# A change to a kernel

A Trainium2 kernel in Tile for eight cores. Each change is traced through the code before it is run; then its result is given, and at the end why.

## The inputs

From the reference program:

~~~python
D_MODEL = 1024
BATCH = 1
SEQ = 128
DEPTH = 1
DEC_BATCH = 1
DEC_SEQ = 1024
PAST_LEN = 128
GRID_W = 64
HEAD_DIM = 64
ATTN_WIDTH = D_MODEL // 2
N_HEADS = ATTN_WIDTH // HEAD_DIM
N_KV_HEADS = max(N_HEADS // 4, 1)
Q_PER_KV = N_HEADS // N_KV_HEADS
KV_WIDTH = N_KV_HEADS * HEAD_DIM
CONV_WIDTH = D_MODEL - ATTN_WIDTH
CONV_K = 3
WINDOW = 128
BLOCK = 128
ROPE_BASE = 10000.0
AXIS_DIM = HEAD_DIM // 2
N_FREQ = AXIS_DIM // 2
N_GROUPS = 4
EXPERTS_PER_GROUP = 8
N_EXPERTS = N_GROUPS * EXPERTS_PER_GROUP
TOP_K = 2
D_EXPERT = D_MODEL // 4
IN_WIDTH = ATTN_WIDTH + 2 * KV_WIDTH + 3 * CONV_WIDTH
EPS = 1e-6
NEG = -1e30
SCALE = HEAD_DIM ** -0.5
kernel_name = "hybrid_swa_shortconv_hmoe_diffusion_step"
_drawn_inputs = setup_float32
def setup_float32(seed: int = 0) -> dict:
    key = jax.random.key(0)
    ks = jax.random.split(key, 32)
    f32 = jnp.float32
    def nrm(k, shape, scale):
        return jax.random.normal(k, shape, f32) * scale
    L, D = DEPTH, D_MODEL
    return {
        "x_prompt": nrm(ks[0], (BATCH, SEQ, D), 1.0),
        "x_sample": nrm(ks[1], (DEC_BATCH, DEC_SEQ, D), 1.0),
        "cache_k": nrm(ks[2], (DEC_BATCH, DEPTH, PAST_LEN, N_KV_HEADS, HEAD_DIM), 1.0),
        "cache_v": nrm(ks[3], (DEC_BATCH, DEPTH, PAST_LEN, N_KV_HEADS, HEAD_DIM), 1.0),
        "c": nrm(ks[4], (DEC_BATCH, D), 1.0),
        "c_ctx": nrm(ks[5], (D,), 1.0),
        "w_mod": nrm(ks[6], (L, D, 6 * D), 0.5 * D ** -0.5),
        "b_mod": nrm(ks[7], (L, 6 * D), 0.02),
        "norm1_g": 1.0 + nrm(ks[8], (L, D), 0.02),
        "w_in": nrm(ks[9], (L, D, IN_WIDTH), D ** -0.5),
        "conv_w": nrm(ks[10], (L, CONV_K, CONV_WIDTH), CONV_K ** -0.5),
        "conv_b": nrm(ks[11], (L, CONV_WIDTH), 0.02),
        "sink": nrm(ks[12], (L, N_HEADS), 0.5),
        "attn_out_g": 1.0 + nrm(ks[13], (L, ATTN_WIDTH), 0.02),
        "conv_out_g": 1.0 + nrm(ks[14], (L, CONV_WIDTH), 0.02),
        "w_o": nrm(ks[15], (L, ATTN_WIDTH + CONV_WIDTH, D), (ATTN_WIDTH + CONV_WIDTH) ** -0.5),
        "norm2_g": 1.0 + nrm(ks[16], (L, D), 0.02),
        "w_coarse": nrm(ks[17], (L, D, N_GROUPS), D ** -0.5),
        "b_coarse": nrm(ks[18], (L, N_GROUPS), 0.01),
        "w_fine": nrm(ks[19], (L, D, N_EXPERTS), D ** -0.5),
        "b_fine": nrm(ks[20], (L, N_EXPERTS), 0.01),
        "w_gate": nrm(ks[21], (L, N_EXPERTS, D, D_EXPERT), D ** -0.5),
        "w_up": nrm(ks[22], (L, N_EXPERTS, D, D_EXPERT), D ** -0.5),
        "w_down": nrm(ks[23], (L, N_EXPERTS, D_EXPERT, D), D_EXPERT ** -0.5),
        "final_g": 1.0 + nrm(ks[24], (D,), 0.02),
    }
def setup_float32(seed=0):
    import zlib
    import numpy as np
    out = dict(_drawn_inputs(seed))
    spreads = {}
    factors = {'norm1_g': 3.063,
     'conv_b': 8.0,
     'sink': 64.0,
     'attn_out_g': 8.0,
     'conv_out_g': 5.815,
     'norm2_g': 3.738,
     'b_coarse': 6.193,
     'b_fine': 8.0,
     'final_g': 8.106,
     'cache_k': 8.0,
     'cache_v': 8.0}
    for name, (base, spread) in spreads.items():
        noise = np.random.default_rng([zlib.crc32(name.encode()), seed]).standard_normal(out[name].shape)
        drawn = base * np.exp(spread * noise) if base else spread * noise
        out[name] = __import__('jax').numpy.asarray(drawn.astype(out[name].dtype))
    for name, factor in factors.items():
        out[name] = (out[name] * factor).astype(out[name].dtype)
    return out
def setup_inputs():
    return {k: jnp.asarray(v).astype(jnp.bfloat16) for k, v in setup_float32(0).items()}
~~~

## The kernel

This version passes the check below. Parts that the changes do not touch are left out, as marked.

~~~python
from contextlib import ExitStack
import numpy as np
import ml_dtypes
import concourse.bass as bass
from concourse import mybir
BF = mybir.dt.bfloat16
F32 = mybir.dt.float32
ALU = mybir.AluOpType
ACT = mybir.ActivationFunctionType
AXX = mybir.AxisListType.X
AX = ("core_a", "core_b", "hbm")
RG = [list(range(8))]
D = 1024
SCALE = 64 ** -0.5
NEG = -1e30
EPS = 1e-6
W = 28
LNEXP = "natural_log_exp_and_others"
def input_shard_spec():
    return {}
def _consts():
    c = {}
    bf = ml_dtypes.bfloat16
    c["ident"] = np.eye(128, dtype=np.float32)
    c["identb"] = np.eye(128).astype(bf)
    inv = (10000.0 ** (-np.arange(16, dtype=np.float32) / 16)).astype(np.float32)
    t = np.arange(1024)
    ang = np.zeros((64, 1024), np.float32)
    rows = (t // 64).astype(np.float32)
    cols = (t % 64).astype(np.float32)
    for d in range(64):
        f = inv[d % 16]
        ang[d] = (rows if d < 32 else cols) * f
    C = np.cos(ang).astype(np.float32)
    S = np.sin(ang).astype(np.float32)
    for d in range(64):
        if (d % 32) < 16:
            S[d] = -S[d]
    C = np.concatenate([C, C], 0).reshape(128, 8, 128)
    S = np.concatenate([S, S], 0).reshape(128, 8, 128)
    c["rope"] = np.stack([C, S], 2).transpose(1, 0, 2, 3).reshape(8 * 128, 256).copy()
    mq = np.zeros((8, 128, 512), np.float32)
    q = np.arange(128)[:, None]
    j = np.arange(128)[None, :]
    for b in range(8):
        mq[b, :, 0:128] = np.where((j <= q) if b < 7 else False, 0, NEG)
        mq[b, :, 128:256] = np.where((j >= q) if b > 0 else False, 0, NEG)
    mt = np.stack([mq[:, :, 0:128].transpose(0, 2, 1), mq[:, :, 128:256].transpose(0, 2, 1)], 2)
    c["maskq"] = mq.reshape(8 * 128, 512).astype(bf)
    c["maskt"] = mt.reshape(8 * 128, 256).astype(bf)
    em = np.ones((8, 148), np.float32)
    em[0, 0] = 0
    em[7, 129] = 0
    em[0, 130] = 0
    em[7, 147] = 0
    c["edge"] = np.repeat(em[:, None, :], 128, 1).reshape(8 * 128, 148).copy()
    oh = np.zeros((128, 8), np.float32)
    for p in range(128):
        oh[p, p // 16] = 1
    c["hsel"] = oh
    sel = np.zeros((32, 32, 128), np.float32)
    for e in range(32):
        sel[e, e, :] = 1
    c["gsel"] = sel.reshape(32, 32 * 128).astype(bf)
    c["utri"] = np.triu(np.ones((72, 72)), 1).astype(bf)
    cs = np.zeros((2, 144), np.float32)
    cs[0, 0:128] = 1
    cs[1, 128:144] = 1
    c["csel"] = cs.astype(bf)
    c["iw"] = np.repeat(np.arange(1, W + 1)[None, :], 128, 0).astype(bf)
    return c
def kernel(tc, ins, outs):
    nc = tc.nc
    V, A, G, T, SY = nc.vector, nc.scalar, nc.gpsimd, nc.tensor, nc.sync
    cst = {k: nc.inline_tensor(v, name="cst_" + k) for k, v in _consts().items()}
    pid = nc.partition_id()
    with tc.sbuf_pool(name="sb", bufs=1) as sb, ExitStack() as early0, ExitStack() as early, \
            tc.psum_pool(name="ps", bufs=5) as ps, nc.allow_low_precision(reason="hi/lo splits"):
        def bank(dt=F32):
            n = 512 if dt == F32 else 1024
            return ps.tile([128, n], dt, name="bank", tag="bank")
        def cbank(dt=F32):
            n = 512 if dt == F32 else 1024
            return ps.tile([128, n], dt, name="cbank", tag="cv", bufs=3)
        big = early0.enter_context(tc.sbuf_pool(name="big", bufs=1))
        ea = early.enter_context(tc.sbuf_pool(name="ea", bufs=1))
        wk = early.enter_context(tc.sbuf_pool(name="wk", bufs=2))
        def slot(i, name):
            return big.tile([128, 6144], BF, name=name, tag="big%d" % i)
        def cload(name, shape, dt, src=None, eng=SY):
            t_ = (ea if name in ("maskq", "maskt", "edge") else sb).tile(shape, dt, name=name)
            eng.dma_start(out=t_[:], in_=src if src is not None else cst[name][:, :])
            return t_
        def vrows(t_, eng, names):
            r = 0
            for nm, n in names:
                ap = ins[nm]
                while len(ap.shape) > 1:
                    ap = ap[0] if ap.shape[0] == 1 else ap.flatten()
                eng.dma_start(out=t_[r:r + n, :], in_=ap.rearrange("(r p) -> r p", p=128))
                r += n
        A.preload_act_table_set(LNEXP)
        identb = sb.tile([128, 128], BF, name="identb")
        Vc = ea.tile([16, 128], BF, name="Vc")
        vrows(Vc, SY, (("c", 8), ("c_ctx", 8)))
        SY.dma_start(out=identb[:], in_=cst["identb"][:, :])
        wmt = slot(0, "wm")
        wm1 = wmt[:, 0:2048].rearrange("p (k n) -> p k n", k=8)
        wm2 = wmt[:, 2048:6144].rearrange("p (k n) -> p k n", k=8)
        wmsrc = ins["w_mod"][0].rearrange("(k p) n -> p k n", p=128)
        SY.dma_start(out=wm1, in_=wmsrc[:, :, bass.ds(pid * 256, 256)])
        xs, xp = ins["x_sample"][0], ins["x_prompt"][0]
        xt = ea.tile([128, D], BF, name="xt")
        xx = ea.tile([20, D], BF, name="xx")
        SY.dma_start(out=xt[:], in_=xs[bass.ds(pid * 128, 128), :])
        SY.dma_start(out=xx[0:1], in_=xs[bass.ds(((pid + 1) % 8) * 128, 1), :])
        SY.dma_start(out=xx[1:2], in_=xp[bass.ds((pid * 16 + 127) % 128, 1), :])
        SY.dma_start(out=xx[2:18], in_=xp[bass.ds(pid * 16, 16), :])
        SY.dma_start(out=xx[18:19], in_=xp[bass.ds((pid * 16 + 16) % 128, 1), :])
        SY.dma_start(out=xx[19:20], in_=xs[bass.ds(((pid + 7) % 8) * 128 + 127, 1), :])
        ident = cload("ident", [128, 128], F32)
        Vt = ea.tile([96, 128], BF, name="Vt")
        vrows(Vt, SY, (("b_mod", 48), ("norm1_g", 8), ("norm2_g", 8), ("final_g", 8), ("attn_out_g", 4),
                       ("conv_out_g", 4), ("conv_w", 12), ("conv_b", 4)))
        onesb = sb.tile([128, 128], BF, name="onesb")
        V.memset(onesb[:], 1.0)
        onesf = sb.tile([128, 128], F32, name="onesf")
        V.memset(onesf[:], 1.0)
        epsc = sb.tile([128, 1], F32, name="epsc")
        V.memset(epsc[:], EPS)
        negh = sb.tile([128, 8], F32, name="negh")
        V.memset(negh[:], -0.5)
        def rsq(t_):
            G.tensor_tensor(t_[:], t_[:], negh[0:t_.shape[0], 0:t_.shape[1]], ALU.pow)
        def rsqw(out, ss, n):
            A.activation(out, ss, ACT.Ln, bias=epsc[0:out.shape[0], :], scale=1.0 / n)
            A.activation(out, out, ACT.Exp, scale=-0.5)
        vps = bank(BF)
        T.transpose(vps[:, 0:16], Vc[:, :], identb[0:16, 0:16])
        cT = sb.tile([128, 16], F32, name="cT")
        V.tensor_copy(cT[:], vps[:, 0:16])
        th = sb.tile([128, 16], F32, name="th")
        A.activation(th[:], cT[:], ACT.Exp, scale=-1.0)
        V.tensor_scalar(th[:], th[:], 1.0, None, ALU.add)
        V.reciprocal(th[:], th[:])
        sl = sb.tile([128, 16], F32, name="sl")
        V.tensor_tensor(sl[:], th[:], cT[:], ALU.mult)
        slr = sb.tile([128, 8, 4], BF, name="slr")
        slv = sl[:].rearrange("p (c k) -> p k c", c=2)
        V.tensor_copy(slr[:, :, 0:2], slv)
        V.tensor_tensor(slr[:, :, 2:4], slv, slr[:, :, 0:2], ALU.subtract)
        def modpart(name, wm_, nj, dep=None):
            mps = bank()
            for j in range(nj):
                for k in range(8):
                    mm_ = T.matmul(mps[:, 4 * j:4 * j + 4], wm_[:, k, 128 * j:128 * j + 128], slr[:, k, :], start=k == 0, stop=k == 7)
                    if dep is not None:
                        after(mm_, dep)
            mm1 = sb.tile([128, nj, 4], F32, name=name + "a")
            V.tensor_copy(mm1[:], mps[:, 0:4 * nj].rearrange("p (j c) -> p j c", c=4))
            mmy = sb.tile([128, 2 * nj], F32, name=name + "b")
            V.tensor_tensor(mmy[:].rearrange("p (j c) -> p j c", c=2), mm1[:, :, 0:2], mm1[:, :, 2:4], ALU.add)
            return mmy
        mmy = modpart("m1", wm1, 2)
        mal1 = sb.tile([128, 8, 4], F32, name="mal1")
        mal2 = sb.tile([128, 8, 8], F32, name="mal2")
        gate = sb.tile([1, 1], F32, name="gate")
        kd = nc.dram_tensor("kd", [1024, 256], BF)
        vd = nc.dram_tensor("vd", [1024, 260], BF)
        kpa = ea.tile([128, 8, 32], BF, name="kpa")
        vpa = ea.tile([128, 388], BF, name="vpa")
        ccs = ExitStack()
        cc = ccs.enter_context(tc.collective(replica_groups=RG, shared_outs=[mal1[:], mal2[:], kpa[:], vpa[:], kd[:, :], vd[:, :]], sems=6))
        inc = cc.remote_dma_broadcast_einops(mal1[:], mmy[:], remote_sem=cc.sems[0], repeat="R p f -> S p R f")
        gi = G.tensor_copy(gate[:], mmy[0:1, 0:1])
        cc.wait_inc(cc.sems[0], inc, acquire=[mal1[:]])
        def after(ins_, on, sync=False):
            tc.add_manual_dep(ins_.ins, on.ins.name, mybir.DependencyInfo(
                mybir.DependencyClass.Sync if sync else mybir.DependencyClass.NoSync, mybir.DependencyReason.DATA))
            return ins_
        def gated(ins_):
            return after(ins_, gi, True)
        wsrc = ins["w_in"][0].rearrange("(k p) n -> p k n", p=128)
        winA = slot(1, "winA").rearrange("p (k n) -> p k n", k=8)
        winB = slot(2, "winB").rearrange("p (k n) -> p k n", k=8)
        winC = slot(3, "winC").rearrange("p (k n) -> p k n", k=8)
        SY.dma_start(out=winA[:, :, 512:768], in_=wsrc[:, :, 512:768])
        gated(SY.dma_start(out=winA[:, :, 0:512], in_=wsrc[:, :, 0:512]))
        rope = ea.tile([128, 256], F32, name="rope")
        gated(SY.dma_start(out=rope[:], in_=cst["rope"][bass.ds(pid * 128, 128), :]))
        ckt = ea.tile([128, 128], BF, name="ckt")
        cvt = ea.tile([128, 128], BF, name="cvt")
        SY.dma_start(out=ckt[:], in_=ins["cache_k"][0, 0].rearrange("s k d -> s (k d)"))
        SY.dma_start(out=cvt[:], in_=ins["cache_v"][0, 0].rearrange("s k d -> s (k d)"))
        sinkb = sb.tile([128, 8], BF, name="sinkb")
        SY.dma_start(out=sinkb[:], in_=ins["sink"][0:1, :].to_broadcast([128, 8]))
        maskq = cload("maskq", [128, 512], BF, cst["maskq"][bass.ds(pid * 128, 128), :])
        maskt = cload("maskt", [128, 256], BF, cst["maskt"][bass.ds(pid * 128, 128), :])
        for j in range(3):
            gated(SY.dma_start(out=winB[:, :, 256 * j:256 * j + 256], in_=wsrc[:, :, 768 + 512 * j:1024 + 512 * j]))
        gated(SY.dma_start(out=wm2, in_=wmsrc[:, :, bass.ds(pid * 512 + 2048, 512)]))
        edge = cload("edge", [128, 148], F32, cst["edge"][bass.ds(pid * 128, 128), :])
        hsel = cload("hsel", [128, 8], F32)
        utri = sb.tile([72, 72], BF, name="utri")
        SY.dma_start(out=utri[:], in_=cst["utri"][:, :])
        csel = sb.tile([2, 144], BF, name="csel")
        SY.dma_start(out=csel[:], in_=cst["csel"][:, :])
        iw = sb.tile([128, W], BF, name="iw")
        SY.dma_start(out=iw[:], in_=cst["iw"][:, :])
        wr = sb.tile([128, 8, 36], BF, name="wr")
        SY.dma_start(out=wr[:, :, 0:4], in_=ins["w_coarse"][0].rearrange("(k p) n -> p k n", p=128))
        SY.dma_start(out=wr[:, :, 4:36], in_=ins["w_fine"][0].rearrange("(k p) n -> p k n", p=128))
        brow = sb.tile([1, 36], BF, name="brow")
        SY.dma_start(out=brow[:, 0:4], in_=ins["b_coarse"][:, :])
        SY.dma_start(out=brow[:, 4:36], in_=ins["b_fine"][:, :])
        wo = sb.tile([128, 8, D], BF, name="wo")
# ... lines 217 to 219 left out
        vT = sb.tile([128, 96], F32, name="vT")
        V.tensor_copy(vT[:], vp2[:, 0:96])
        mod = sb.tile([128, 48, 2], F32, name="mod")
        V.tensor_tensor(mod[:, 0:16], mal1[:].rearrange("p r (j c) -> p (r j) c", c=2),
                        vT[:, 0:16].unsqueeze(2).to_broadcast([128, 16, 2]), ALU.add)
        A1 = sb.tile([128, 8, 2], F32, name="A1")
        V.scalar_tensor_tensor(A1[:], mod[:, 8:16, :], 1.0, vT[:, 48:56].unsqueeze(2).to_broadcast([128, 8, 2]), ALU.add, ALU.mult)
        A2 = sb.tile([128, 8, 2], F32, name="A2")
# ... lines 228 to 233 left out
            def _c(self, r):
                if self.prev is not None:
                    after(r, self.prev)
                self.prev = r
                return r
            def matmul(self, *a_, **k_):
                return self._c(nc.tensor.matmul(*a_, **k_))
            def transpose(self, *a_, **k_):
                return self._c(nc.tensor.transpose(*a_, **k_))
        T = Chain()
        ssq = sb.tile([128, 2], F32, name="ssq")
        V.memset(ssq[:], 1.0)
        junk = wk.tile([128, D], BF, name="junk")
        V.tensor_tensor_reduce(junk[:], xt[:], xt[:], 1.0, 0.0, ALU.mult, ALU.add, ssq[:, 0:1])
        junk = wk.tile([128, D], BF, name="junk")
        A.activation(junk[0:20], xx[:, :], ACT.Square, accum_out=ssq[0:20, 1:2])
        rs1 = sb.tile([128, 2], F32, name="rs1")
        V.tensor_scalar(rs1[:], ssq[:], 1.0 / D, EPS, ALU.mult, ALU.add)
        rsq(rs1)
        dg = ea.tile([128, 2, 2, 128], BF, name="dg")
# ... lines 254 to 257 left out
        hh = ea.tile([128, 8, 148], BF, name="hh")
        hl = ea.tile([128, 8, 148], BF, name="hl")
        xT = sb.tile([128, 8, 144], BF, name="xT")
# ... lines 261 to 264 left out
        for k in range(8):
            pa = pas[k // 3][:, 148 * (k % 3):148 * (k % 3) + 148]
            for l in range(2):
                T.matmul(pa[:, 1:129], xt[:, 128 * k:128 * k + 128], dg[:, 0, l], start=l == 0, stop=l == 1)
            for c0, o0, n in ((0, 129, 19), (19, 0, 1)):
                for l in range(2):
                    T.matmul(pa[:, o0:o0 + n], xx[:, 128 * k:128 * k + 128], dg[0:20, 1, l, c0:c0 + n], start=l == 0, stop=l == 1)
        h32 = ea.tile([128, 8, 148], F32, name="h32")
        for q_ in range(3):
# ... lines 274 to 284 left out
        H = (hh, hl)
# ... lines 286 to 293 left out
        MX = sb.tile([128, 2, 8, 146], BF, name="MX")
        V.memset(MX[:, :, 0:4, 128:130], 0.0)
        SW = [(i + 16) % 32 for i in range(32)]
# ... lines 297 to 300 left out
        kf = ea.tile([128, 144], F32, name="kf")
        kw = ea.tile([128, 128], F32, name="kw")
# ... lines 303 to 308 left out
        K2 = ea.tile([128, 2, 2, 640], BF, name="K2")
        khl = ea.tile([128, 2, 128], BF, name="khl")
        kpl = ea.tile([128, 2, 16], BF, name="kpl")
# ... lines 312 to 315 left out
        V2 = ea.tile([128, 5, 2, 2, 65], BF, name="V2")
        V.memset(V2[:, 3:5], 0.0)
        V.memset(V2[:, 3:5, 0, :, 64:65], 1.0)
        vmy = ea.tile([16, 388], BF, name="vmy")
# ... lines 320 to 335 left out
        A.copy(vmy[:, 260:388], vp[0:16, 0:128])
        incs = [cc.remote_dma_broadcast_einops(kd[:, :], khl[:].rearrange("p l t -> p (l t)"), remote_sem=cc.sems[1], repeat="R t d -> S (R t) d"),
                cc.remote_dma_broadcast_einops(kpa[:], kpl[:].rearrange("p l t -> p (l t)"), remote_sem=cc.sems[2], repeat="R p f -> S p R f"),
                cc.remote_dma_broadcast_einops(vd[:, :], V2[:, 3].rearrange("p l g d -> p (l g d)"), remote_sem=cc.sems[3], repeat="R t d -> S (R t) d"),
                cc.remote_dma_broadcast_einops(vpa[:], vmy[:], remote_sem=cc.sems[4], repeat="R t f -> S (R t) f")]
        gate2 = sb.tile([1, 1], F32, name="gate2")
        gi2 = after(G.tensor_copy(gate2[:], vmy[0:1, 260:261]), cc.last_trigger)
        for i_, ap in enumerate((kd[:, :], kpa[:], vd[:, :], vpa[:])):
            cc.wait_inc(cc.sems[1 + i_], incs[i_], acquire=[ap])
        cps = bank(BF)
        T.transpose(cps[:, 0:128], ckt[:], identb[:])
        for g in range(2):
            for half in range(2):
# ... lines 349 to 352 left out
                for i_, off in enumerate((1, 7)):
                    SY.dma_start(out=dst[:, :, 128 + 128 * i_:256 + 128 * i_],
                                 in_=kd[bass.ds(((pid + off) % 8) * 128 + 64 * g, 64), :].rearrange("p (l t) -> p l t", l=2))
        for i_, off in enumerate((1, 7)):
            lvl = SY.dma_start(out=V2[:, 1 + i_].rearrange("p l g d -> p (l g d)"), in_=vd[bass.ds(((pid + off) % 8) * 128, 128), :])
        after(V.tensor_copy(V2[:, 4, 0, :, 0:64], cvt[:].rearrange("p (g d) -> p g d", g=2)), lkh)
        qr = ea.tile([128, 4, 146], F32, name="qr")
        qw = ea.tile([128, 4, 128], F32, name="qw")
# ... lines 361 to 366 left out
        mmy2 = modpart("m2", wm2, 4)
        inc = cc.remote_dma_broadcast_einops(mal2[:], mmy2[:], remote_sem=cc.sems[5], repeat="R p f -> S p R f")
        gate3 = sb.tile([1, 1], F32, name="gate3")
        gi3 = after(G.tensor_copy(gate3[:], mmy2[0:1, 0:1]), cc.last_trigger)
        for j in range(3):
            after(after(SY.dma_start(out=winC[:, :, 256 * j:256 * j + 256], in_=wsrc[:, :, 1024 + 512 * j:1280 + 512 * j]), gi3, True), lvl)
        for k in (4, 0):
            after(after(SY.dma_start(out=wo[:, k:k + 4], in_=wosrc[:, k:k + 4]), gi3, True), lvl)
        cc.wait_inc(cc.sems[5], inc, acquire=[mal2[:]])
        ccs.close()
        V.tensor_tensor(mod[:, 16:48], mal2[:].rearrange("p r (j c) -> p (r j) c", c=2),
# ... lines 378 to 385 left out
        qhl = ea.tile([128, 2, 4, 146], BF, name="qhl")
        V.tensor_copy(qhl[:, 0], qr[:])
        V.tensor_tensor(qhl[:, 1], qr[:], qhl[:, 0], ALU.subtract)
        QS = ea.tile([128, 8, 128], BF, name="QS")
        QP = ea.tile([128, 8, 16], BF, name="QP")
# ... lines 391 to 396 left out
        sink8 = sb.tile([128, 8], F32, name="sink8")
        after(V.tensor_scalar(sink8[:], sinkb[:], 8.0, None, ALU.mult), lkh)
        def wcv(k, c):
            m, j = c % 4, c // 4
            o = 256 * j + 128 * (m % 2)
            return (winB if m < 2 else winC)[:, k, o:o + 128]
        cn = ea.tile([128, 4, 146], F32, name="cn")
        sq32 = ea.tile([128, 4, 146], F32, name="sq32")
        cps_ = {}
        def conv_mm(m, js):
            if m not in cps_:
                cps_[m] = cbank()
            cp = cps_[m]
            for j in js:
                for k in range(8):
                    for l in range(2):
                        T.matmul(cp[:, 148 * j:148 * j + 148], wcv(k, 4 * j + m),
                                 H[l][:, k, 0:148], start=k + l == 0, stop=k + l == 8)
            if 2 in js:
                conv_ew(m)
        def conv_ew(m):
            cp = cps_[m]
            xm = wk.tile([128, 148], F32, name="xm")
            A.copy(xm[:], cp[:, 296:444])
            u = wk.tile([128, 148], F32, name="u")
# ... lines 422 to 426 left out
            ya, yb, yc = (wk.tile([128, 146], F32, name=n_) for n_ in ("ya", "yb", "yc"))
# ... lines 428 to 434 left out
        a2f = ea.tile([128, 8, 144], F32, name="a2f")
        for c, s, n in ((0, slice(0, 128), 128), (1, slice(128, 144), 16)):
            after(G.tensor_copy(a2f[:, :, s], A2[:, :, c:c + 1].to_broadcast([128, 8, n])), lkh)
        b2h = sb.tile([128, 2, 8, 2], BF, name="b2h")
        V.tensor_copy(b2h[:, 0], B2)
        lb2h = V.tensor_tensor(b2h[:, 1], B2, b2h[:, 0], ALU.subtract)
        rb = sb.tile([72, 2, 36], F32, name="rb")
        b2r = sb.tile([72, 2, D], BF, name="b2r")
# ... lines 443 to 448 left out
        rph = sb.tile([2, 2, 36], BF, name="rph")
        A.copy(rph[:, 0], rp[0:2, 0:36])
        V.tensor_tensor(rph[:, 1], rp[0:2, 0:36], rph[:, 0], ALU.subtract)
        b2t = sb.tile([2, D], BF, name="b2t")
# ... lines 453 to 468 left out
        mxs = sb.tile([128, 8], F32, name="mxs")
        for h in range(8):
# ... lines 471 to 474 left out
            jk = wk.tile([128, 512], BF, name="jk")
            V.tensor_tensor_reduce(jk[:], sp[:], maskq[:], 1.0, -3e38, ALU.add, ALU.max, mxs[:, h:h + 1])
        mb = sb.tile([128, 8], BF, name="mb")
        V.tensor_tensor(mb[:], mxs[:], sink8[:], ALU.max)
        nm = sb.tile([128, 8], F32, name="nm")
        V.tensor_scalar(nm[:], mb[:], -1.0, None, ALU.mult)
        dm = ea.tile([128, 8, 128], BF, name="dm")
# ... lines 482 to 486 left out
        es = sb.tile([128, 8], F32, name="es")
# ... lines 488 to 490 left out
        as2 = sb.tile([128, 2], F32, name="as2")
        attn = ea.tile([128, 8, 64], F32, name="attn")
        den = sb.tile([128, 8], F32, name="den")
        PP = {}
        def pass2(g):
            Ph = wk.tile([128, 4, 512], BF, name="Ph")
            Pl = wk.tile([128, 4, 512], BF, name="Pl")
            for kb in range(4):
# ... lines 499 to 507 left out
                p32 = wk.tile([128, 512], F32, name="p32", bufs=4)
# ... lines 509 to 512 left out
        def pv_g(g):
# ... lines 514 to 525 left out
            jk2 = wk.tile([128, 256], BF, name="jk2")
# ... lines 527 to 534 left out
        vpv = vpa[:, 0:260].rearrange("p (l g d) -> p l g d", l=2, g=2)
        SY.dma_start(out=outs[2].rearrange("a b s k d -> (a b s) (k d)"), in_=vpa[:, 260:388])
        SY.dma_start(out=outs[3].rearrange("a b s k d -> (a b s) k d"), in_=vpv[:, 0, :, 0:64])
        pp = bank()
        for g in range(2):
            for l in range(2):
                T.matmul(pp[64 * g:64 * g + 64, 0:128], QP[:, 4 * g:4 * g + 4].rearrange("p h t -> p (h t)"), K2[:, g, l, 0:128], start=l == 0, stop=l == 1)
        skp = sb.tile([128, 8], F32, name="skp")
        skc = sb.tile([128, 1], F32, name="skc")
        V.tensor_tensor_reduce(skp[:], sink8[:], hsel[:], 1.0, 0.0, ALU.mult, ALU.add, skc[:])
        pm = sb.tile([128, 1], F32, name="pm")
# ... lines 546 to 548 left out
        pP = ea.tile([128, 128], F32, name="pP")
        pden = sb.tile([128, 1], F32, name="pden")
        A.activation(pP[:], pp[:, 0:128], ACT.Exp, scale=SCALE, bias=pm[:], accum_out=pden[:])
        pes = sb.tile([128, 1], F32, name="pes")
# ... lines 553 to 560 left out
        pTh = ea.tile([128, 128], BF, name="pTh")
        pTl = ea.tile([128, 128], BF, name="pTl")
# ... lines 563 to 568 left out
        rc = sb.tile([128, 146], F32, name="rc")
# ... lines 570 to 582 left out
        pa32 = ea.tile([128, 4, 16], F32, name="pa32")
        V.tensor_copy(pa32[:], po[:, 0:64].rearrange("p (m t) -> p m t", t=16))
        psq = ea.tile([128, 4, 16], F32, name="psq")
# ... lines 586 to 590 left out
        pr = sb.tile([128, 16], F32, name="pr")
# ... lines 592 to 597 left out
        def w_o_half(half, ds):
            for d in ds:
                for k in half:
                    for l in range(2):
                        w_o_mm(half, d, k, l)
        def w_o_mm(half, d, k, l):
            T.matmul(wps[d // 3][:, 146 * (d % 3):146 * (d % 3) + 146], wo[:, k, 128 * d:128 * d + 128], MX[:, l, k],
                     start=(k == 4 and l == 0 and d % 3 == 0), stop=(half[0] == 0 and k == 3 and l == 1), skip_group_check=True)
        w_o_half((4, 5, 6, 7), range(0, 4))
        attf = attn[:].rearrange("p h d -> p (h d)")
        ass = sb.tile([128, 1], F32, name="ass")
# ... lines 609 to 620 left out
        x2 = sb.tile([128, 8, 144], F32, name="x2")
        XA = sb.tile([128, 2, 8, 144], BF, name="XA")
        sqb = sb.tile([128, 8, 144], BF, name="sqb")
# ... lines 624 to 628 left out
        xa32 = ea.tile([128, 8, 144], F32, name="xa32")
# ... lines 630 to 646 left out
        T = nc.tensor
# ... lines 648 to 650 left out
        rcv = lt.tile([128, 4, 8, 8 * W], BF, name="rcv")
        yrc = lt.tile([128, 4, 2, D], BF, name="yrc")
        ds_ = lt.tile([128, 8, D], BF, name="ds_")
        dp = lt.tile([128, D], BF, name="dp")
        wgu, wdn = [], []
        for e in range(4):
            t_ = slot(e, "wexp%d" % e)
            gv = t_[:, 0:4096].rearrange("p (k n) -> p k n", k=8)
            dv = t_[:, 4096:6144].rearrange("p (k n) -> p k n", k=2)
            SY.dma_start(out=gv[:, :, 0:256], in_=ins["w_gate"][0, bass.ds(pid * 4 + e, 1)].rearrange("o (k p) n -> p (o k) n", p=128))
            SY.dma_start(out=gv[:, :, 256:512], in_=ins["w_up"][0, bass.ds(pid * 4 + e, 1)].rearrange("o (k p) n -> p (o k) n", p=128))
            SY.dma_start(out=dv, in_=ins["w_down"][0, bass.ds(pid * 4 + e, 1)].rearrange("o (k p) n -> p (o k) n", p=128))
            wgu.append(gv)
            wdn.append(dv)
        rt = lambda n_, sh, dt=F32: sb.tile([72] + sh, dt, name=n_)
# ... lines 666 to 679 left out
        for i in range(2):
            V.scalar_tensor_tensor(fm[:, i].rearrange("p (g e) -> p g e", e=8), gm[:, i].unsqueeze(2).to_broadcast([72, 4, 8]), NEG,
                                   lg[:, i, 4:36].rearrange("p (g e) -> p g e", e=8), ALU.mult, ALU.add)
            V.max(t8[:, i], fm[:, i])
            V.tensor_scalar(mask[:, i], fm[:, i], t8[:, i, 1:2], None, ALU.is_ge)
        rk = bank()
        T.matmul(rk[0:72, 0:32], utri[:], mask[:, 0], start=True, stop=True)
        T.matmul(rk[0:72, 32:64], onesb[0:72, 0:72], mask[:, 0], start=True, stop=False)
        T.matmul(rk[0:72, 32:64], utri[:], mask[:, 1], start=False, stop=True)
        code = rt("code", [2, 32], BF)
        lcode = V.scalar_tensor_tensor(code[:], rk[0:72, 0:64].rearrange("p (i e) -> p i e", i=2), 1.0, mask[:], ALU.add, ALU.mult)
        h2r = lt.tile([72, 2, D], BF, name="h2r")
        for i in range(2):
            A.activation(h2r[:, i], hps[i][0:72, :], ACT.Copy, scale=r2[:, i:i + 1])
            if not i:
                G.tensor_tensor(h2r[:, i], h2r[:, i], b2r[:, i], ALU.add)
            else:
                after(V.tensor_tensor(h2r[:, i], h2r[:, i], b2r[:, i], ALU.add), lcode)
        S = lt.tile([72, 4, 2, 8, W], BF, name="S")
        cview = code[:].rearrange("p i (r e) -> p e i r", e=4)
        for e in range(4):
            cv_ = cview[:, e].unsqueeze(3).to_broadcast([72, 2, 8, W])
            iv_ = iw[0:72, :].unsqueeze(1).unsqueeze(1).to_broadcast([72, 2, 8, W])
            if e < 3:
                li = V.tensor_tensor(S[:, e], cv_, iv_, ALU.is_equal)
                if e == 0:
                    after(li, lcode)
            else:
                sd = lt.tile([72, 2 * 8 * W], F32, name="sd")
                G.tensor_tensor(sd[:].rearrange("p (i r w) -> p i r w", i=2, r=8), cv_, iv_, ALU.subtract)
                A.activation(sd[:], sd[:], ACT.Square)
                lS = A.activation(S[:, e].rearrange("p i r w -> p (i r w)"), sd[:], ACT.Relu, scale=-1.0, bias=onesf[0:72, 0:1])
        cc = early.enter_context(tc.collective(replica_groups=RG, shared_outs=[rcv[:], yrc[:], ds_[:], dp[:]], sems=10))
        for e in range(4):
            snd = wk.tile([128, 8, 8, W], BF, name="snd", bufs=4)
            for kk in range(4):
                xpn = bank()
                for k2 in range(2):
                    k = 2 * kk + k2
                    for i in range(2):
                        T.matmul(xpn[:, 8 * W * k2:8 * W * k2 + 8 * W], h2r[:, i, 128 * k:128 * k + 128],
                                 S[:, e, i].rearrange("p r w -> p (r w)"), start=i == 0, stop=i == 1)
                src = xpn[:, 0:16 * W].rearrange("p (k r w) -> p k r w", k=2, r=8)
                dst = snd[:, :, 2 * kk:2 * kk + 2].rearrange("p r k w -> p k r w")
                if kk % 2 == 0:
                    A.copy(dst, src)
                else:
                    V.tensor_copy(dst, src)
            inc = cc.remote_dma_broadcast_einops(rcv[:, e], snd[:].rearrange("p r k w -> p r (k w)"), remote_sem=cc.sems[e], rearrange="R p S f -> S p R f")
            cc.wait_inc(cc.sems[e], inc, acquire=[rcv[:, e]])
        ltrig = cc.last_trigger
        ce = rt("ce", [2, 4])
        V.tensor_tensor(ce[:], lg[:, :, 0:4], cmb, ALU.subtract)
        A.activation(ce[:], ce[:], ACT.Exp)
        pg = rt("pg", [2])
        V.tensor_reduce(pg[:], ce[:], AXX, ALU.add)
        V.reciprocal(pg[:], pg[:])
        df = rt("df", [2])
        V.tensor_tensor(df[:], t8[:, :, 1], t8[:, :, 0], ALU.subtract)
        ldf = A.activation(df[:], df[:], ACT.Exp)
        p1 = rt("p1", [2])
        V.tensor_scalar(p1[:], df[:], 1.0, None, ALU.add)
        V.reciprocal(p1[:], p1[:])
        V.scalar_tensor_tensor(p1[:], p1[:], 0.5, pg[:], ALU.mult, ALU.mult)
        p2 = rt("p2", [2])
        V.tensor_tensor(p2[:], p1[:], df[:], ALU.mult)
        after(A.preload_act_table_set("exp_and_others"), lS)
        gt = rt("gt", [2, 32])
        g2_ = rt("g2_", [2, 32])
        for i in range(2):
            V.tensor_scalar(gt[:, i], fm[:, i], t8[:, i, 0:1], p1[:, i:i + 1], ALU.is_equal, ALU.mult)
            V.tensor_scalar(g2_[:, i], fm[:, i], t8[:, i, 1:2], p2[:, i:i + 1], ALU.is_equal, ALU.mult)
        V.tensor_tensor(gt[:], gt[:], g2_[:], ALU.add)
        W2 = W // 2
        Sg = lt.tile([72, 4, 2, 2, 8, W2], BF, name="Sg")
        gview = gt[:].rearrange("p i (r e) -> p e i r", e=4)
        CT = lt.tile([128, 4, 2, 144], BF, name="CT")
        for e in range(4):
            cps2 = bank(BF)
            for j in range(2):
                after(G.tensor_tensor(Sg[:, e, j], S[:, e, :, :, W2 * j:W2 * j + W2], gview[:, e].unsqueeze(3).to_broadcast([72, 2, 8, W2]), ALU.mult), ltrig)
                for i in range(2):
                    T.transpose(cps2[0:8 * W2, 144 * j + 72 * i:144 * j + 72 * i + 72], Sg[:, e, j, i].rearrange("p r w -> p (r w)"), identb[0:72, 0:72])
            V.tensor_copy(CT[0:8 * W2, e], cps2[0:8 * W2, 0:288].rearrange("p (j t) -> p j t", j=2))
        ov = rt("ov", [64])
        ovs = rt("ovs", [1], BF)
        V.tensor_scalar(ov[:], code[:].rearrange("p i e -> p (i e)"), float(W), None, ALU.is_gt)
        V.reduce_max(ovs[:], ov[:], AXX)
        ovp = bank()
        T.matmul(ovp[0:1, 0:1], ovs[:], onesb[0:72, 0:1], start=True, stop=True)
        ovi = sb.tile([1, 1], mybir.dt.int32, name="ovi")
        V.tensor_copy(ovi[:], ovp[0:1, 0:1])
        for e in range(4):
            pgt, pup = cbank(), cbank()
            for f in range(4):
                dst = (pgt, pup)[f // 2]
                for k in range(8):
                    T.matmul(dst[:, 8 * W * (f % 2):8 * W * (f % 2) + 8 * W], wgu[e][:, k, 128 * f:128 * f + 128],
                             rcv[:, e, :, W * k:W * k + W], start=k == 0, stop=k == 7)
            tt = wk.tile([128, 16 * W], F32, name="tt")
            A.activation(tt[:], pgt[:, 0:16 * W], ACT.Tanh, scale=0.5)
            V.scalar_tensor_tensor(tt[:], tt[:], 1.0, pgt[:, 0:16 * W], ALU.add, ALU.mult)
            ab = wk.tile([128, 2, 2, 8, W2], BF, name="ab")
            for f in range(2):
                V.tensor_tensor(ab[:, f].rearrange("p j r w -> p r j w"),
                                tt[:, 8 * W * f:8 * W * f + 8 * W].rearrange("p (r j w) -> p r j w", r=8, j=2),
                                pup[:, 8 * W * f:8 * W * f + 8 * W].rearrange("p (r j w) -> p r j w", r=8, j=2), ALU.mult)
            ysn = wk.tile([128, 2, D], BF, name="ysn")
            for j in range(2):
                for hf in range(2):
                    yp = bank()
                    for f in range(2):
                        T.matmul(yp[0:8 * W2, :], ab[:, f, j].rearrange("p r w -> p (r w)"), wdn[e][:, f, 512 * hf:512 * hf + 512], start=f == 0, stop=f == 1)
                    if hf == 0:
                        A.copy(ysn[0:8 * W2, j, 0:512], yp[0:8 * W2, :])
                    else:
                        V.tensor_copy(ysn[0:8 * W2, j, 512:1024], yp[0:8 * W2, :])
            inc = cc.remote_dma_broadcast_einops(yrc[0:8 * W2, e], ysn[0:8 * W2], remote_sem=cc.sems[4 + e], rearrange="R (S w) j d -> S (R w) j d")
            cc.wait_inc(cc.sems[4 + e], inc, acquire=[yrc[0:8 * W2, e]])
        n_over = nc.values_load(ovi[0:1, 0:1], min_val=0, max_val=72)
        with tc.If(n_over > 0):
            gfo = wk.tile([72, 64], F32, name="gfo", bufs=1)
            V.tensor_tensor(gfo[:], gt[:].rearrange("p i e -> p (i e)"), ov[:], ALU.mult)
            gtp = bank()
            h2f = lt.tile([128, 8, 144], BF, name="h2f")
            for i in range(2):
                T.transpose(gtp[0:32, 72 * i:72 * i + 72], gfo[:, 32 * i:32 * i + 32], ident[0:72, 0:72])
                hfp = bank(BF)
                for k in range(8):
                    T.transpose(hfp[:, 72 * k:72 * k + 72], h2r[:, i, 128 * k:128 * k + 128], identb[0:72, 0:72])
                V.tensor_copy(h2f[:, :, 72 * i:72 * i + 72], hfp[:, 0:576].rearrange("p (k t) -> p k t", k=8))
            gT = wk.tile([32, 144], BF, name="gT", bufs=1)
            V.tensor_copy(gT[:], gtp[0:32, 0:144])
            yT = lt.tile([128, 8, 144], F32, name="yT")
            V.memset(yT[:], 0.0)
            with tc.For_i(0, 32) as e:
                wf = slot(0, "wfall")
                wg = wf[:, 0:4096].rearrange("p (k n) -> p k n", k=8)
                wd = wf[:, 4096:6144].rearrange("p (k n) -> p k n", k=2)
                SY.dma_start(out=wg[:, :, 0:256], in_=ins["w_gate"][0, bass.ds(e, 1)].rearrange("o (k p) n -> p (o k) n", p=128))
                SY.dma_start(out=wg[:, :, 256:512], in_=ins["w_up"][0, bass.ds(e, 1)].rearrange("o (k p) n -> p (o k) n", p=128))
                SY.dma_start(out=wd, in_=ins["w_down"][0, bass.ds(e, 1)].rearrange("o (k p) n -> p (o k) n", p=128))
                gs = wk.tile([32, 128], BF, name="gs", bufs=1)
                SY.dma_start(out=gs[:], in_=cst["gsel"][:, bass.ds(e * 128, 128)])
                pgt, pup, pgb = bank(), bank(), bank()
                for f in range(4):
                    dst = (pgt, pup)[f // 2]
                    for k in range(8):
                        T.matmul(dst[:, 144 * (f % 2):144 * (f % 2) + 144], wg[:, k, 128 * f:128 * f + 128], h2f[:, k], start=k == 0, stop=k == 7)
                T.matmul(pgb[:, 0:144], gs[:], gT[:], start=True, stop=True)
                gb = wk.tile([128, 144], F32, name="gb", bufs=1)
                A.copy(gb[:], pgb[:, 0:144])
                t3 = wk.tile([128, 288], F32, name="t3", bufs=1)
                A.activation(t3[:], pgt[:, 0:288], ACT.Tanh, scale=0.5)
                V.scalar_tensor_tensor(t3[:], t3[:], 1.0, pgt[:, 0:288], ALU.add, ALU.mult)
                V.tensor_tensor(t3[:], t3[:], pup[:, 0:288], ALU.mult)
                ab2 = wk.tile([128, 2, 144], BF, name="ab2", bufs=1)
                V.tensor_tensor(ab2[:], t3[:].rearrange("p (f t) -> p f t", f=2), gb[:].unsqueeze(1).to_broadcast([128, 2, 144]), ALU.mult)
                for d0, nd in ((0, 3), (3, 3), (6, 2)):
                    yp = bank()
                    for d in range(nd):
                        for f in range(2):
                            T.matmul(yp[:, 144 * d:144 * d + 144], wd[:, f, 128 * (d0 + d):128 * (d0 + d) + 128], ab2[:, f], start=f == 0, stop=f == 1)
                    yv = yT[:, d0:d0 + nd].rearrange("p d t -> p (d t)")
                    V.tensor_tensor(yv, yv, yp[:, 0:144 * nd], ALU.add)
            for d in range(8):
                for c, s in cls:
                    V.scalar_tensor_tensor(x2[:, d, s], yT[:, d, s], G2[:, d, c:c + 1], x2[:, d, s], ALU.mult, ALU.add)
        yps = [cbank() for _ in range(3)]
        for e in range(4):
            for d in range(8):
                yd = yps[d // 3][:, 144 * (d % 3):144 * (d % 3) + 144]
                for j in range(2):
                    T.matmul(yd, yrc[0:8 * W2, e, j, 128 * d:128 * d + 128], CT[0:8 * W2, e, j],
                             start=(e == 0 and j == 0 and d % 3 == 0), stop=(e == 3 and j == 1), skip_group_check=True)
        zb = lt.tile([128, 8, 144], BF, name="zb")
        sq3 = lt.tile([128, 8, 144], BF, name="sq3")
        fps = bank()
        o1, o2 = bank(BF), bank(BF)
        for d in range(8):
            yd = yps[d // 3][:, 144 * (d % 3):144 * (d % 3) + 144]
            for c, s in cls:
                V.scalar_tensor_tensor(x2[:, d, s], yd[:, s], G2[:, d, c:c + 1], x2[:, d, s], ALU.mult, ALU.add)
            A.activation(sq3[:, d], x2[:, d], ACT.Square)
            V.tensor_scalar(zb[:, d], x2[:, d], fg[:, d:d + 1], None, ALU.mult)
            T.transpose(o1[:, 128 * d:128 * d + 128], zb[:, d, 0:128], identb[:])
            T.transpose(o2[0:16, 128 * d:128 * d + 128], zb[:, d, 128:144], identb[:])
        for d in range(8):
            T.matmul(fps[:, 0:1], sq3[:, d, 0:128], onesb[:, 0:1], start=d == 0, stop=d == 7)
        for d in range(8):
            T.matmul(fps[0:16, 1:2], sq3[:, d, 128:144], onesb[:, 0:1], start=d == 0, stop=d == 7)
        r3_ = sb.tile([128, 2], F32, name="r3_")
        V.memset(r3_[:], 1.0)
        V.tensor_scalar(r3_[:, 0:1], fps[:, 0:1], 1.0 / D, EPS, ALU.mult, ALU.add)
        V.tensor_scalar(r3_[0:16, 1:2], fps[0:16, 1:2], 1.0 / D, EPS, ALU.mult, ALU.add)
        rsq(r3_)
        zs = lt.tile([128, D], BF, name="zs")
        zp = lt.tile([16, D], BF, name="zp")
        V.tensor_scalar(zs[:], o1[:], r3_[:, 0:1], None, ALU.mult)
        A.activation(zp[:], o2[0:16, :], ACT.Copy, scale=r3_[0:16, 1:2])
        inc = cc.remote_dma_broadcast_einops(ds_[:], zs[:], remote_sem=cc.sems[8], repeat="R t d -> S t R d")
        inc2 = cc.remote_dma_broadcast_einops(dp[:], zp[:], remote_sem=cc.sems[9], repeat="R t d -> S (R t) d")
        cc.wait_inc(cc.sems[8], inc, acquire=[ds_[:]])
        cc.wait_inc(cc.sems[9], inc2, acquire=[dp[:]])
        SY.dma_start(out=outs[1].rearrange("a (r t) d -> t (a r) d", t=128), in_=ds_[:])
        SY.dma_start(out=outs[0].rearrange("a s d -> (a s) d"), in_=dp[:])
~~~

## The check

Each version is built for the chip and then run in the instruction-level simulator with its race detector on. The run must end, and the outputs must be finite and agree with the reference within bounds. A version can fail by a data race, a semaphore race, a deadlock, NaN or inf, wrong values, a read of memory that it has not written, or a refusal by the build. The simulator fills memory that was never written with NaN and refuses most reads of bytes that still belong to an earlier tile. Tile gives a tile its slot at its first write; tiles of one tag take their slots in the order in which the code first writes them, while other ready work may be reordered; a deadlock over slots is found when the kernel is built.

## Change 1, to the kernel above

~~~diff
--- before.py
+++ after.py
@@ -3,6 +3,7 @@
 import ml_dtypes
 import concourse.bass as bass
 from concourse import mybir
+from concourse.libnrt import get_dma_mask_from_physical, logical_to_physical_core_id
 BF = mybir.dt.bfloat16
 F32 = mybir.dt.float32
 ALU = mybir.AluOpType
@@ -877,9 +878,18 @@
         zp = lt.tile([16, D], BF, name="zp")
         V.tensor_scalar(zs[:], o1[:], r3_[:, 0:1], None, ALU.mult)
         A.activation(zp[:], o2[0:16, :], ACT.Copy, scale=r3_[0:16, 1:2])
-        inc = cc.remote_dma_broadcast_einops(ds_[:], zs[:], remote_sem=cc.sems[8], repeat="R t d -> S t R d")
-        inc2 = cc.remote_dma_broadcast_einops(dp[:], zp[:], remote_sem=cc.sems[9], repeat="R t d -> S (R t) d")
-        cc.wait_inc(cc.sems[8], inc, acquire=[ds_[:]])
-        cc.wait_inc(cc.sems[9], inc2, acquire=[dp[:]])
+        for arm in tc.SwitchCoreId([mybir.EngineType.Pool], n=256):
+            me = int(arm) % 128
+            base = arm.logical - arm.logical % 8
+            phys = [logical_to_physical_core_id(base + r, arm.node_id_4) for r in range(8)]
+            masks = [get_dma_mask_from_physical(p, phys[0]) for p in phys]
+            r = phys.index(me)
+            to = dict(pid=phys[0] % 8, routing_id=arm.pa.rid, dma_engine_mask=masks[r])
+            cc.remote_dma(ds_[:, r], zs[:], remote_sem=cc.sems[8], **to)
+            cc.remote_dma(dp[16 * r:16 * r + 16], zp[:], remote_sem=cc.sems[9], **to)
+            if r == 0:
+                total = sum(bin(m).count("1") for m in masks)
+                cc.wait_inc(cc.sems[8], total, acquire=[ds_[:]])
+                cc.wait_inc(cc.sems[9], total, acquire=[dp[:]])
         SY.dma_start(out=outs[1].rearrange("a (r t) d -> t (a r) d", t=128), in_=ds_[:])
         SY.dma_start(out=outs[0].rearrange("a s d -> (a s) d"), in_=dp[:])
~~~

### Trace

1. The diff by hunk.
 - Import hunk: adds `get_dma_mask_from_physical` and `logical_to_physical_core_id`. No memory is touched.
 - Tail hunk, removed: two broadcasts, `zs` to `ds_` on `cc.sems[8]` and `zp` to `dp` on `cc.sems[9]`, and two waits that every core ran with the counts `inc` and `inc2`.
 - Tail hunk, added: a `tc.SwitchCoreId` over Pool with 256 arms. Each arm sends `zs` into `ds_[:, r]` and `zp` into `dp[16 * r:16 * r + 16]` at one addressed core. An arm with `r == 0` also waits on sems 8 and 9 with the count `total`.
 - Unchanged after the hunk: the two `SY.dma_start` lines that read `ds_[:]` and `dp[:]`. They stand outside the loop.

2. New names. `me`, `base`, `phys`, `masks`, `r`, `to` and `total` are Python values, set in each arm before use. `phys` has eight entries, one per logical rank of the group of eight that holds `arm.logical`. `phys.index(me)` needs `me = int(arm) % 128` to be among them; that depends on the numbering of `arm`, which the printed lines do not define. The Trainium skill does not say how these helpers number cores, so this stays open and carries no verdict.

3. Shapes. `ds_` is `[128, 8, D]` BF16, so `ds_[:, r]` is `[128, 1024]`, the shape of `zs`. For r = 0 the bytes per partition are 0 to 2047, for r = 3 they are 6144 to 8191, for r = 7 they are 14336 to 16383. `dp` is `[128, D]`, and `dp[16 * r:16 * r + 16]` is `[16, 1024]`, the shape of `zp`: rows 0-15, 48-63 and 112-127 for r = 0, 3 and 7. The eight slices are disjoint and cover both tiles on the receiver, the same layout as the removed `"S t R d"` and `"S (R t) d"`. No new tile appears, so no space is added.

4. Does each send still follow its source? `zs` is written by `V.tensor_scalar(zs[:], ...)` and `zp` by `A.activation(zp[:], ...)`, both in code before the switch. The sends name `zs[:]` and `zp[:]` as operands, so Tile's tracked read-after-write dependency orders them. That closes the source side.

5. Where do the sends go? `to` holds `pid=phys[0] % 8` and `routing_id=arm.pa.rid`. The `pid` uses `phys[0]` in every arm, never `phys[r]` and never a loop over receivers. For the core with r = 0 the target is the rank 0 core itself; for r = 3 it is rank 0; for r = 7 it is rank 0. So rank 0 receives eight slices of each tile, and ranks 1 to 7 receive none. The removed broadcasts had `S` in the destination, and thus reached every core.

6. Semaphore counts on rank 0. Eight senders use `masks[0]` to `masks[7]`, and `total` adds the bits of all eight. Full masks of sixteen engines would give 8 × 16 = 128; smaller masks give the smaller sum. Sem 8 gets only the `ds_` sends and sem 9 only the `dp` sends, so neither wait can be filled by the other stream. The wait asks for the whole sum, and not for a part that early engines could supply. Is one increment per mask bit right for a 16-row `zp`? The Trainium skill's DMA page says, for ordinary DMAs, that engine count follows the shapes and that the semaphore still reaches its full increment; it does not give the masked remote case. No contradiction is visible, and the point is left as unknown builder behaviour.

7. Semaphores on ranks 1 to 7. Their sems 8 and 9 receive nothing, and `if r == 0:` leaves them without a wait. No printed wait hangs there: the two waits that every core ran are gone. Deadlock does not follow.

8. Order on rank 0 after the switch. `acquire=[ds_[:]]` and `acquire=[dp[:]]` tie the tiles to the waits, and the later SP DMAs read those tiles. The arms are traced at build time, so Tile sees an acquire before the reads. On rank 0 the output DMAs follow the complete counts, with valid data.

9. Who writes `ds_` and `dp` on ranks 1 to 7 before the two output DMAs? The printed uses of `ds_` are its `lt.tile` line, `shared_outs`, the sends with their acquire, and the output DMA. The uses of `dp` are the same. No memset or local copy fills either. An r = 3 core sends `zs` to rank 0, skips the waits, and its own `ds_` has no landed byte.

10. Does such a core skip the output DMA? `SY.dma_start(out=outs[1]..., in_=ds_[:])` is indented at the level of the `for`, after it, so it is outside both the switch and the `r == 0` condition. It runs on all eight cores. On rank 3 it reads 128 × 16384 bytes of `ds_`, and the next line reads 128 × 2048 bytes of `dp`. Not even the core's own slice is locally present, since its own send also went to rank 0.

11. What lies in those bytes? `lt` is opened in left-out lines, so whether its addresses are fresh or reused from an earlier pool cannot be read. Fresh bytes hold the simulator's NaN; reused bytes still belong to an earlier tile, and that read is refused. In both cases the read is of memory this tile never had written. A Python-level acquire in the rank 0 arm does not write bytes on rank 3.

12. Can the missing data be harmless? If only rank 0's outputs are compared and a plain copy of unwritten bytes is tolerated, rank 0's data from steps 3, 6 and 8 would be right. That is a real way through, since all cores formerly wrote identical outputs and a gather to one core looks purposeful. It does not remove the reads on the other seven cores, and the check names a read of unwritten memory as a failure.

13. The arithmetic before the tail, `r3_`, `o1`, `o2` and `x2`, is unchanged, and every earlier collective wait stands. Only the final exchange differs.

14. Weighing: the certain fault is the unconditional output reads of `ds_` and `dp` on ranks 1 to 7, with no write there on any schedule. The open points on mask counts and core numbering rank below it. If the simulator lets the copy through, NaN in those cores' outputs would be next. The forecast is a read of unwritten or stale bytes, with some room for a pass through rank 0's outputs alone.

Verdict before the run: it reads memory that it has not written, or goes out of bounds (chance of passing: 27 in 100).

### Result

The version read memory that it had not written, or went out of bounds.

~~~text
concourse.bass_interp.WorkerFailure: Worker process crashed during simulation: 2 (exit code 1), 3 (exit code 1), 4 (exit code 1), 5 (exit code 1), 6 (exit code 1), 7 (exit code 1), 8 (exit code 1)
Worker 2 raised RuntimeError: Attempt to read data for sbuf tensor ds__1573 (id: 153) accessed memory that's potentially conflicting with
- qr_512 (line 360, id: 67)
- qw_513 (line 361, id: 68)
- qhl_638 (line 387, id: 72)
- QS_641 (line 390, 
~~~

## Trying a fix

Step 10 found it. Workers 2 to 8, likely ranks 1 to 7, crash reading `ds__1573`; step 11's reuse case explains the conflicts with `qr_512`, `qw_513`, `qhl_638` and `QS_641`, where the message is cut. Both output DMAs need rank 0's condition, which keeps the gather.

~~~diff
--- before.py
+++ after.py
@@ -892,4 +892,5 @@
                 cc.wait_inc(cc.sems[8], total, acquire=[ds_[:]])
                 cc.wait_inc(cc.sems[9], total, acquire=[dp[:]])
-        SY.dma_start(out=outs[1].rearrange("a (r t) d -> t (a r) d", t=128), in_=ds_[:])
-        SY.dma_start(out=outs[0].rearrange("a s d -> (a s) d"), in_=dp[:])
+        with tc.If(pid < 1):
+            SY.dma_start(out=outs[1].rearrange("a (r t) d -> t (a r) d", t=128), in_=ds_[:])
+            SY.dma_start(out=outs[0].rearrange("a s d -> (a s) d"), in_=dp[:])
~~~

Only rank 0 receives the slices, and only rank 0 would now read `ds_` and `dp`, after the counts of sems 8 and 9; no other core touches them. New risks: `pid` must serve as a branch condition and agree with `r`, and `outs[0]` and `outs[1]` stay unwritten on seven cores, which fails if the check compares every core. An error in the mask counts may also have been hidden. Passing is somewhat likelier than not. Chance of passing: 62 in 100.

The patched version passed the check.

The run confirms that rank 0's outputs suffice for the check and that `pid` serves as a branch condition which agrees there with `r`; it does not show how another reader would take the other cores' outputs, and the patched version was not run on a chip. Of the seven workers' errors only worker 2's is printed, so that all seven crashed reading `ds_` is inferred; the pass with the reads confined to rank 0 bears it out. The patch cures the fault, since the reads of undelivered bytes are gone, and keeps the gather. It gives up `outs[0]` and `outs[1]` on the seven other cores, where `outs[2]` and `outs[3]` are still written.

## Why change 1 failed

The rule is the check's: most reads of bytes that still belong to an earlier tile are refused, and the reads of `ds_` here were not let through. In the tools, `cc.wait_inc` as called here only declares a count; a read after the join waits for the largest over the arms, and the join pads the other arms up to it, so the seven cores' wait passes with no data delivered.

The kernel before the change was protected by `repeat="R t d -> S t R d"` and `repeat="R t d -> S (R t) d"`, pushes into every core's tiles, with the acquires behind them. Nothing in the printed code would stop a chip from copying stale bytes to those cores' outputs; whether that harms depends on who reads them, which the printed code does not settle (not run).

The trace in hindsight. The forecast was right, and for the true cause: steps 5, 9 and 10 decided it. Step 7 is false in "without a wait" and in "the two waits that every core ran are gone": a `cc.wait_inc` as called here executes nothing by itself, and the reads after the join do wait for the largest count. Its "receive nothing" holds for the sends alone, since the join pads the count on those cores. Step 9's "skips the waits" is false for the same reason, and so is step 1 where it says that every core ran the removed waits and that the `r == 0` arm itself waits. The absence of a hang was right, but the padding explains it. Step 11 rested on left-out lines for `lt`; the message settles it as reused bytes. Step 12's doubt is settled: the copy is not tolerated, though the patched version's pass shows that `outs[0]` and `outs[1]` written by core 0 alone suffice for the check. The core numbering of step 2 and the mask count of step 6 held in the patched version's run.

To carry over. When an all-core broadcast becomes a send to one core, check that every later read of the destination tile is confined to that core, or that something else writes the bytes read on the other cores; a wait count declared in one arm of a switch does not show that data arrived on the others.
